# A change to a kernel

A Trainium2 kernel in raw Bass. Each change is traced through the code before it is run; then its result is given, and at the end why.

## The inputs

From the reference program:

~~~python
D_MODEL = 1024
BATCH = 1
SEQ = 256
DEPTH = 1
RW_HEAD_DIM = 64
RW_WIDTH = D_MODEL // 2
RW_HEADS = RW_WIDTH // RW_HEAD_DIM
RW_DECAY_RANK = 64
RW_ICLR_RANK = 64
RW_GATE_RANK = 128
RW_GN_EPS = 64e-5
RET_QK_DIM = 64
RET_QK_WIDTH = D_MODEL // 2
RET_HEADS = RET_QK_WIDTH // RET_QK_DIM
RET_V_DIM = 2 * RET_QK_DIM
RET_V_WIDTH = RET_HEADS * RET_V_DIM
RET_CHUNK = 128
ROPE_BASE = 10000.0
RET_GN_EPS = 1e-5
D_FF = 2816
CONV_WIDTH = 3
RMS_EPS = 1e-6
RW_SIZES = (RW_WIDTH, RW_WIDTH, RW_WIDTH, RW_DECAY_RANK, RW_ICLR_RANK, RW_GATE_RANK)
RET_SIZES = (RET_QK_WIDTH, RET_QK_WIDTH, RET_V_WIDTH, RET_V_WIDTH)
RW_COLS = sum(RW_SIZES)
RET_COLS = sum(RET_SIZES)
IN_SIZES = (RW_COLS, RET_COLS, D_MODEL, D_MODEL)
IN_COLS = sum(IN_SIZES)
D_PLE = 256
D_MIX = 2 * D_MODEL
GM_WIDTH = D_MIX // 2
GM_HEADS = 8
GM_HEAD_DIM = GM_WIDTH // GM_HEADS
GM_CHUNK = 128
SSM_WIDTH = D_MIX - GM_WIDTH
SSM_HEAD_DIM = 64
SSM_HEADS = SSM_WIDTH // SSM_HEAD_DIM
SSM_GROUPS = 2
def setup_inputs(seed=0):
    out = dict(first_inputs(seed))
    for name, value in second_inputs(seed + 1).items():
        if name != "x":
            out[name + "_2"] = value
    return out
def setup_inputs(seed=0):
    import zlib
    import numpy as np
    out = dict(_drawn_inputs(seed))
    spreads = {}
    factors = {'rw_w2': 8.0,
     'rw_lnx_b': 8.0,
     'ffn_conv_b': 6.462,
     'gm_ln_g_2': 5.082,
     'gm_ln_b_2': 35.112,
     'conv_b_2': 5.285,
     'ffn2_norm_2': 2.736,
     'ple_norm_2': 18.365,
     'ple_b_gate_2': 64.0}
    for name, (base, spread) in spreads.items():
        noise = np.random.default_rng([zlib.crc32(name.encode()), seed]).standard_normal(out[name].shape)
        drawn = base * np.exp(spread * noise) if base else spread * noise
        out[name] = jnp.asarray(drawn.astype(out[name].dtype))
    for name, factor in factors.items():
        out[name] = (out[name] * factor).astype(out[name].dtype)
    return out
~~~

## The kernel

This version passes the check below. Parts that the changes do not touch are left out, as marked.

~~~python
from contextlib import ExitStack
import numpy as np
import concourse.bass as bass
from concourse import mybir
F32 = mybir.dt.float32
F32R = mybir.dt.float32r
I32 = mybir.dt.int32
ACT = mybir.ActivationFunctionType
ALU = mybir.AluOpType
AX_X = mybir.AxisListType.X
P = 128
T = 256
D = 1024
KD = D // P
NHALF = T // P
# ... lines 16 to 18 left out
FF = 2816
KF = FF // P
# ... lines 21 to 23 left out
RING = 4
UNIT = 2048
STREAM = (
# ... lines 27 to 31 left out
FIRST = {}
UNITS = 0
for _name, _n in STREAM:
    FIRST[_name] = UNITS
# ... lines 36 to 65 left out
COL = {}
# ... lines 67 to 78 left out
RMS_EPS = 1e-6
# ... lines 80 to 86 left out
def shape_constants():
# ... lines 88 to 106 left out
    for tile in range(4):
        for q in range(2):
            row = np.exp((np.arange(P, dtype=np.float32) + 1) * log_gamma[2 * tile + q])
# ... lines 110 to 114 left out
def two_layers(nc, io, out):
    x_d = io["x"]
# ... lines 117 to 127 left out
    row_w = {
        "mix_out": io["w_out"], "conv_down": io["ffn_w_down"], "ffn1_down": io["ffn1_w_down_2"],
        "mix2_out": io["w_out_2"], "ffn2_down": io["ffn2_w_down_2"], "ple_gate": io["ple_w_gate_2"],
# ... lines 131 to 133 left out
    with ctx:
        def sb(name, shape, dt=F32, scope=ctx):
            return scope.enter_context(nc.sbuf_tensor(name, shape, dt))
# ... lines 137 to 142 left out
        w_hi = sb("w_hi", [P, RING, UNIT], F32R)
        x_hi = sb("x_hi", [P, KD, T], F32R)
        x_lo = sb("x_lo", [P, KD, T], F32R)
# ... lines 146 to 152 stand in the diff
        wr.close()
        w_lo = sb("w_lo", [P, RING, UNIT], F32R)
        nx = ExitStack()
        xn = sb("xn", [P, NHALF, D], F32, nx)
# ... lines 157 to 162 left out
        vr_rm = sb("vr_rm", [P, NHALF, D], F32, m1)
        sg_rm = sb("sg_rm", [P, NHALF, D], F32, m1)
# ... lines 165 to 229 left out
        row_mix = sb("row_mix", [P, D], F32, m1)
# ... lines 231 to 234 left out
        h_hi = sb("h_hi", [P, KF, T], F32R, ff)
        h_lo = sb("h_lo", [P, KF, T], F32R, ff)
# ... lines 237 to 240 left out
        row_ffn = sb("row_ffn", [P, D], F32, ff)
        ff.close()
        m2 = ExitStack()
        y2_hi = sb("y2_hi", [P, 16, T], F32R, m2)
        y2_lo = sb("y2_lo", [P, 16, T], F32R, m2)
# ... lines 246 to 275 left out
        gsig = sb("gsig", [P, NHALF, D], F32, pl)
# ... lines 277 to 279 left out
        pb = [ctx.enter_context(nc.psum_tensor(f"bank{i}", [P, 512], F32)) for i in range(8)]
# ... lines 281 to 284 left out
        def at(n, it, per):
            return n if it is None else it * per + n
        def in_turns(eng, units, body):
            turns = units // TURN if units >= 2 * TURN else 0
# ... lines 289 to 292 left out
            for j in range(TURN * turns, units):
                body(j, None)
        raw_landed = [sem(f"raw_landed{i}") for i in range(RING)]
        hi_split, lo_split, unit_used = sem("hi_split"), sem("lo_split"), sem("unit_used")
        S = sem
        block = ctx.enter_context(nc.Block())
# ... lines 299 to 305 stand in the diff
                dst = w_raw[:, u % RING, :].rearrange("p (k n) -> p k n", k=nk)
                sp.dma_start(dst, src).then_inc(raw_landed[u % RING], 16)
            def columns(name, w, first, nk, width):
                def body(j, it):
                    per_block = KD // nk
                    c = at(first + (j // per_block) * width, it, 4 // per_block * width)
                    k = j % per_block * nk
                    load(FIRST[name] + j, it, nk, w[:, k:k + nk, bass.ds(c, width)])
                in_turns(sp, dict(STREAM)[name], body)
            def pairs(name):
                def body(j, it):
                    load(FIRST[name] + j, it, 8, pair_k[name][j % 2][:, :, bass.ds(at(j // 2 * 256, it, 512), 256)])
                in_turns(sp, 2 * PAIRS, body)
            def rows(name):
                def body(j, it):
                    src = row_w[name][bass.ds(at(j * 256, it, 1024), 256), :]
                    load(FIRST[name] + j, it, 2, src.rearrange("(k p) n -> p k n", p=P))
                in_turns(sp, dict(STREAM)[name], body)
# ... lines 324 to 331 left out
            rows("conv_down")
            pairs("ffn1_up")
            rows("ffn1_down")
            columns("uvz", w_in2_k, 0, 4, 512)
            columns("xbc", w_in2_k, 3 * D, 8, 256)
            rows("mix2_out")
            pairs("ffn2_up")
            rows("ffn2_down")
            rows("ple_gate")
            rows("ple_proj")
            for m in range(NHALF):
                sp.wait_ge(S("out_ready"), m + 1)
                sp.dma_start(out[m * P:(m + 1) * P, :], xn[:, m, :]).then_inc(S("out_stored"), 16)
            sp.wait_ge(S("out_stored"), 32)
        @block.gpsimd
        def _(pool):
# ... lines 348 to 353 stand in the diff
            pool.dma_start(posi[:, :], io["positions"]).then_inc(S("trig_small"), 16)
            pool.dma_start(lvl[:, :, :], kc[:, KIND["level"]:KIND["level"] + LEVELS // 2, :].rearrange(
                "p a (b n) -> p (a b) n", n=CHUNK)).then_inc(S("rw_small"), 16)
# ... lines 357 to 375 stand in the diff
            for j in range(LEVELS):
                if j:
# ... lines 378 to 383 left out
            for i, src in enumerate((q_rm, kr_rm)):
# ... lines 385 to 399 left out
            pool.dma_start(row_mix[:, :], row_of("mix_post")).then_inc(S("mix_row"), 16)
# ... lines 401 to 405 left out
            for m in range(NHALF):
                pool.dma_start(resid[:, m, :], x_d[m * P:(m + 1) * P, :]).then_inc(S("mix_row"), 16)
            def split_hidden(name):
                def body(j, it):
                    p, b = at(j, it, 4), j % 2
                    pool.wait_ge(S(name + "_hid"), at(j + 3, it, 4))
                    pool.tensor_copy(h_hi[:, bass.ds(at(2 * j, it, 8), 2), :],
                                     hid[:, b, :].rearrange("p (i n) -> p i n", i=2)).then_inc(S(name + "_hhi"), 1)
                    pool.wait_ge(S(name + "_hhi"), at(j + 1, it, 4))
                    pool.tensor_tensor(h_lo[:, bass.ds(at(2 * j, it, 8), 2), :],
                                       hid[:, b, :].rearrange("p (i n) -> p i n", i=2),
                                       h_hi[:, bass.ds(at(2 * j, it, 8), 2), :],
# ... lines 418 to 430 stand in the diff
            pool.dma_start(w_dt[:, :, :], w_in2_k[:, :, DT_COL:DT_COL + 16]).then_inc(S("dt_small"), 16)
            for i, name in enumerate(("dt_bias_2", "a_log_2", "d_skip_2")):
# ... lines 433 to 436 left out
            rsqrt(gm_s[:, 22:24], gm_s[:, 18:20], "gm_var", AGAIN["gm_var"][1] + 1, "gm_rt")
            rsqrt(gm_s[:, 30:32], gm_s[:, 26:28], "gm_ms", AGAIN["gm_ms"][1] + 1, "gm_rt")
            rsqrt(dt_s[:, 11, 0, 12:16], dt_s[:, 11, 0, 4:8], "ssm_ms", AGAIN["ssm_ms"][1] + 1, "ssm_rt")
            norm(4)
            split_hidden("ffn2")
            norm(5)
            pool.wait_ge(S("norm_tr"), 24)
# ... lines 444 to 447 left out
            norm(6)
        @block.tensor
        def _(pe):
            def mm3_t(dst, w_slot, c0, x_h, x_l, first, last):
# ... lines 452 to 462 stand in the diff
                    mm.then_inc(unit_used, 1)
            def unit_r(u, it, nk, k0, ktotal, x_h, x_l, banks, part=None):
                if not part:
                    pe.wait_ge(lo_split, at(u + 1, it, 4))
                width = UNIT // nk
                for k in range(nk) if part is None else (part,):
                    for m in range(NHALF):
                        for c in range(width // 512):
                            for n, (x, w) in enumerate(((x_h, w_hi), (x_h, w_lo), (x_l, w_hi))):
                                o = k * width + c * 512
                                mm = pe.matmul(pb[banks[m][c]][:, :], x[:, k0 + k, m * P:(m + 1) * P],
                                               w[:, u % RING, o:o + 512], start=(k0 + k == 0 and n == 0),
                                               stop=(k0 + k == ktotal - 1 and n == 2))
                if part in (None, 3):
                    mm.then_inc(unit_used, 1)
            def fill(step):
                for n in range(BEFORE[step], BEFORE[step] + WEAVE[step]):
                    j, part = divmod(n, 4)
# ... lines 481 to 494 left out
                    if j < 12:
                        b = j // 2 % 2
                        unit_r(u, None, 4, 4 * (j % 2), 8, x_hi, x_lo, ((4 + 2 * b,), (5 + 2 * b,)), part)
                    elif j < 20:
                        unit_t(u, None, 8, x_hi, x_lo, (4 + j % 4,), part)
                    else:
                        unit_t(u, None, 4, yrw_hi, yrw_lo, (4 + 2 * (j - 20), 5 + 2 * (j - 20)), part)
            OUT = ((4, 5), (6, 7))
            def rows(name, ktotal, x_h, x_l, banks=OUT, ready=None):
                for j in range(dict(STREAM)[name]):
# ... lines 505 to 510 stand in the diff
                        for m in range(NHALF):
                            k = 2 * b + i
                            tr = pe.transpose(pb[b][:, i * T + m * P:i * T + (m + 1) * P],
# ... lines 514 to 528 stand in the diff
            def low_rank(first_bank, left, right):
# ... lines 530 to 547 left out
            def by_token(src, first_bank):
                for m in range(NHALF):
                    for t in range(4):
                        tr = pe.transpose(pb[first_bank + m][:, t * P:(t + 1) * P], src[:, t, m * P:(m + 1) * P],
# ... lines 552 to 672 left out
            for b in range(2):
                for i in range(2):
                    for m in range(NHALF):
                        tr = pe.transpose(pb[b][:, i * T + m * P:i * T + (m + 1) * P],
                                          yn[:, m, (2 * b + i) * P:(2 * b + i + 1) * P], ident)
                tr.then_inc(S("rw_yt"), 1)
            fill("yt")
            pe.wait_ge(S("rw_ln"), 4)
            for i, src in enumerate((q_rm, kr_rm)):
                pe.wait_ge(S("ret_rot"), i + 1)
                for b in range(2):
                    for t in (2 * b, 2 * b + 1):
                        for m in range(NHALF):
                            tr = pe.transpose(pb[2 * i + b][:, t % 2 * T + m * P:t % 2 * T + (m + 1) * P],
                                              src[:, m, t * P:(t + 1) * P], ident)
                    tr.then_inc(S("ret_tr"), 1)
# ... lines 689 to 725 left out
            for b in range(4):
                for i in range(2):
                    for m in range(NHALF):
                        k = 2 * b + i
                        tr = pe.transpose(pb[b][:, i * T + m * P:i * T + (m + 1) * P],
                                          sg_rm[:, m, k * P:(k + 1) * P], ident)
                tr.then_inc(S("ret_yt"), 1)
            fill("rest0")
            fill("rest1")
            pe.wait_ge(S("ret_done"), 2)
# ... lines 736 to 762 stand in the diff
            pe.wait_ge(S("dt_wlo"), AGAIN["dt_wlo"][1] + 1)
            for m in range(NHALF):
                for k in range(KD):
                    for n, (x, w) in enumerate(((x_hi, w_dt_hi), (x_hi, w_dt_lo), (x_lo, w_dt_hi))):
                        mm = pe.matmul(pb[4][:, 16 * m:16 * m + 16], x[:, k, m * P:(m + 1) * P], w[:, k, :],
                                       start=(k == 0 and n == 0), stop=(k == KD - 1 and n == 2))
            mm.then_inc(S("dt_mm"), 1)
            pe.wait_ge(S("gm_small"), 48)
            for h in range(8):
                tr = pe.transpose(pb[h // 4][:, h % 4 * P:(h % 4 + 1) * P], ws_raw[:, h, :], ident)
            tr.then_inc(S("gm_wt"), 1)
# ... lines 774 to 792 left out
            for m in range(NHALF):
                for t in range(8):
                    tr = pe.transpose(pb[2 * m + t // 4][:, t % 4 * P:(t % 4 + 1) * P], xbc_f[:, t, m * P:(m + 1) * P],
                                      ident)
                tr.then_inc(S("ssm_tr"), 1)
            pe.wait_ge(S("dt_used"), AGAIN["dt_used"][1] + 1)
            for g in range(2):
                tr = pe.transpose(pb[4][:, g * P:(g + 1) * P], xbc_f[:, 8 + g, 0:P], ident)
            tr.then_inc(S("ssm_tr"), 1)
# ... lines 802 to 833 left out
                    mm.then_inc(S("ssm_y"), 1)
# ... lines 835 to 845 stand in the diff
                for m in range(NHALF):
                    tr = pe.transpose(pb[0][:, k * T + m * P:k * T + (m + 1) * P], p_rm[:, m, k * P:(k + 1) * P], ident)
            tr.then_inc(S("ple_tr"), 1)
            pe.wait_ge(S("ple_lo"), 1)
            rows("ple_proj", 2, p_hi, p_lo, banks=((0, 1), (2, 3)))
        @block.scalar
        def _(act):
            nxt = [0]
            def split(u, it=None):
                act.wait_ge(raw_landed[u % RING], at(16 * (u // RING + 1), it, 16))
                if u >= RING:
                    act.wait_ge(unit_used, at(u - RING + 1, it, 4))
                act.activation(w_hi[:, u % RING, :], w_raw[:, u % RING, :], ACT.Copy).then_inc(hi_split, 1)
            def ahead(u):
                while nxt[0] < min(u + RING, UNITS):
                    split(nxt[0])
                    nxt[0] += 1
            def in_step(name, body):
                def step(j, it):
                    if it is None:
                        ahead(FIRST[name] + j)
                    else:
                        split(FIRST[name] + j + RING - 1, it)
                    body(j, it)
                    if it is not None and j == 3:
                        nxt[0] = FIRST[name] + units // 4 * 4 + RING - 1
# ... lines 872 to 885 stand in the diff
                    act.activation(dst[:, k, :], bank(banks[k // 2], 2)[:, k % 2, :], ACT.Copy,
                                   scale=col(name, k)).then_inc(S(signal), 1)
# ... lines 888 to 894 stand in the diff
            norm_split(0, "mix_pre")
            def rw_copy(j, it):
                act.wait_ge(unit_used, FIRST["rw"] + j + 1)
# ... lines 898 to 901 left out
            in_step("rw", rw_copy)
            ahead(FIRST["ret"] - 1)
# ... lines 904 to 910 left out
            def behind(step):
                done = BEFORE[step] // 4
                while evacuated[0] < done:
                    j = evacuated[0]
                    if j >= 12 or j % 2:
                        act.wait_ge(unit_used, FIRST["ret"] + j + 1)
# ... lines 917 to 930 left out
            act.activation(t2, t1[:, :, :], ACT.Square).then_inc(S("rw_sq"), 1)
# ... lines 932 to 946 left out
            act.activation(e_pos[:, :, :], css[:, :, :], ACT.Exp, scale=-DECAY_SCALE).then_inc(S("rw_e"), 1)
            act.wait_ge(S("rw_e"), 1)
            act.activation(css[:, :, :], css[:, :, :], ACT.Exp, scale=DECAY_SCALE).then_inc(S("rw_e"), 1)
            act.activation(b_f[:, :, :], b_f[:, :, :], ACT.Exp, scale=-DECAY_SCALE).then_inc(S("rw_e"), 1)
# ... lines 951 to 979 left out
            for t in range(4):
                act.wait_ge(S("rw_yt"), t // 2 + 1)
                act.activation(ytmp[:, t, :], bank(t // 2, 2)[:, t % 2, :], ACT.Identity, bias=col("lnx_b", t),
                               scale=col("lnx_w", t)).then_inc(S("rw_ln"), 1)
# ... lines 984 to 1003 left out
            for j in range(4):
                ahead(FIRST["branch_ret"] + j)
# ... lines 1006 to 1022 stand in the diff
                act.wait_ge(unit_used, at(FIRST["conv_up"] + j + 1, it, 4))
                act.wait_ge(S("conv_hid"), at(j // 2 + 1, it, 2))
                for i in range(2):
                    tile = at(22 * side + j // 2 * 2 + i, it, 4)
                    act.activation((cval if side else cgate)[:, b, i, :], bank(j % 4, 2)[:, i, :], ACT.Identity,
                                   bias=cols[:, bass.ds(tile + COL["conv1_b"], 1)],
                                   scale=cols[:, bass.ds(tile + COL["conv1_w"] + 88, 1)]).then_inc(S("conv_tap2"), 1)
                if side:
                    act.wait_ge(S("conv_vfree"), at(j // 2 + 3, it, 2))
# ... lines 1032 to 1039 stand in the diff
                    if j % 2:
                        return
                    b = j // 2 % 2
                    act.wait_ge(unit_used, at(FIRST[name + "_up"] + j + 1, it, 4))
# ... lines 1044 to 1054 stand in the diff
            act.sem_inc(S("uvz_free"), 2)
            ahead(FIRST["uvz"] - 1)
            for j in range(12):
                ahead(FIRST["uvz"] + j)
                if j % 2:
                    act.wait_ge(unit_used, FIRST["uvz"] + j + 1)
# ... lines 1061 to 1065 left out
            for m in range(NHALF):
                act.wait_ge(S("gm_ya"), AGAIN["gm_ya"][1] + m + 1)
                act.activation(vg_rm[:, m, :], u_rm[:, m, :], ACT.Square,
                               accum_out=gm_s[:, 24 + m:25 + m]).then_inc(S("gm_sq"), 1)
            turned_hi(0, "gm_tr", (0, 1, 2, 3), "gm_out", y2_hi, "gm_hi")
            act.wait_ge(S("gm_lo"), 8)
            def xbc_first_tap(j, it):
                act.wait_ge(unit_used, FIRST["xbc"] + j + 1)
                for i in range(2):
                    k = 2 * j + i
                    act.activation(xbc_f[:, k, :], bank(j % 4, 2)[:, i, :], ACT.Identity, bias=col("conv2_b", k),
                                   scale=col("conv2_w", 36 + k)).then_inc(S("xbc_tap3"), 1)
# ... lines 1078 to 1101 left out
            for m in range(NHALF):
                for g in range(2):
                    act.wait_ge(S("ssm_yz"), m + 1)
# ... lines 1105 to 1115 stand in the diff
            act.activation(p_hi[:, :, :], bank(0, 2), ACT.Copy).then_inc(S("ple_hi"), 1)
# ... lines 1117 to 1123 stand in the diff
            def link(ins):
                steps[0] += 1
                ins.then_inc(S("dve_step"), 1)
                dve.wait_ge(S("dve_step"), steps[0])
            def split(u, it=None):
                dve.wait_ge(hi_split, at(u + 1, it, 4))
                dve.tensor_tensor(w_lo[:, u % RING, :], w_raw[:, u % RING, :], w_hi[:, u % RING, :],
                                  ALU.subtract).then_inc(lo_split, 1)
            def ahead(u):
                while nxt[0] < min(u + RING, UNITS):
                    split(nxt[0])
                    nxt[0] += 1
            def in_step(name, body):
                def step(j, it):
                    if it is None:
                        ahead(FIRST[name] + j)
                    else:
                        split(FIRST[name] + j + RING - 1, it)
                    body(j, it)
                    if it is not None and j == 3:
                        nxt[0] = FIRST[name] + units // 4 * 4 + RING - 1
# ... lines 1145 to 1169 stand in the diff
            inv = small[:, SMALL_INV:SMALL_INV + 32]
            for m in range(NHALF):
                ins = dve.tensor_scalar(trig[:, 0, m, :], inv, posf[:, 0, m:m + 1], None, ALU.mult)
            link(ins)
            for i, quarter in enumerate((0.0, 0.25)):
# ... lines 1175 to 1179 left out
                for part in (PI_A, PI_B, PI_C):
                    link(dve.scalar_tensor_tensor(out=rest, in0=turns, scalar=-part, in1=src, op0=ALU.mult, op1=ALU.add))
                    src = rest
                link(dve.tensor_scalar(rest, rest, quarter * TWO_PI, PI_F32, ALU.add, ALU.min))
                ins = dve.tensor_scalar(rest, rest, -PI_F32, None, ALU.max)
                link(ins)
# ... lines 1186 to 1192 stand in the diff
            def shift_mix(j, it):
                dve.wait_ge(S("rw_cp"), j + 1)
# ... lines 1195 to 1201 left out
            in_step("rw", shift_mix)
            ahead(FIRST["ret"] - 1)
# ... lines 1204 to 1210 left out
            def behind(step):
                done = BEFORE[step] // 4
                while 20 + merged_rw[0] < done:
                    j = merged_rw[0]
                    dve.wait_ge(unit_used, FIRST["branch_rw"] + j + 1)
# ... lines 1216 to 1414 left out
            dve.wait_ge(unit_used, FIRST["branch_ret"])
# ... lines 1416 to 1419 left out
            for j in range(4):
                ahead(FIRST["branch_ret"] + j)
                dve.wait_ge(unit_used, FIRST["branch_ret"] + j + 1)
                k = slice(2 * j, 2 * j + 2)
                if j >= 2:
                    dve.wait_ge(S("merged"), j - 1)
                dve.wait_ge(S("merged_rw"), 4)
                link(dve.tensor_tensor(mtmp[:, j % 2, :, :], bank(j, 2), sig_ret[:, k, :], ALU.mult))
# ... lines 1428 to 1453 stand in the diff
            def conv_taps(j, it):
                side, b = j % 2, j // 2 % 2
                c = cval if side else cgate
                free = S("conv_vfree" if side else "conv_gfree")
# ... lines 1458 to 1470 left out
                if side:
                    dve.wait_ge(S("conv_gelu"), at(j // 2 + 1, it, 2))
                    dve.wait_ge(S("conv_vfree"), at(j // 2 + 3, it, 2))
                    dve.wait_ge(S("conv_hlo"), at(j // 2 + 1, it, 2))
# ... lines 1475 to 1482 stand in the diff
                    if j % 2 == 0:
                        return
                    b = j // 2 % 2
                    dve.wait_ge(unit_used, at(FIRST[name + "_up"] + j + 1, it, 4))
                    dve.wait_ge(S(name + "_gfree"), at(j // 2 + 3, it, 2))
                    dve.wait_ge(S(name + "_hlo"), at(j // 2 + 1, it, 2))
# ... lines 1489 to 1507 stand in the diff
            ahead(FIRST["xbc"] - 1)
# ... lines 1509 to 1515 left out
            dve.tensor_scalar(gm_s[:, 18:20], mvar[:, :, 1], RMS_EPS, None, ALU.add).then_inc(S("gm_var"), 1)
# ... lines 1517 to 1569 left out
            dve.tensor_scalar(gm_s[:, 26:28], gm_s[:, 24:26], 1.0 / D, RMS_EPS, ALU.mult, ALU.add).then_inc(S("gm_ms"), 1)
# ... lines 1571 to 1644 left out
            dve.tensor_scalar(dt_s[:, 11, 0, 4:8], dt_s[:, 11, 0, 0:4], 1.0 / 512, RMS_EPS, ALU.mult,
                              ALU.add).then_inc(S("ssm_ms"), 1)
            dve.wait_ge(S("ssm_rt"), AGAIN["ssm_rt"][1] + 1)
            for n in range(4):
# ... lines 1649 to 1660 stand in the diff
            dve.wait_ge(S("ple_small"), 64)
            dve.wait_ge(unit_used, FIRST["ple_proj"])
            for m in range(NHALF):
                for c in range(2):
                    cc = slice(c * 512, (c + 1) * 512)
                    dve.tensor_tensor(gsig[:, m, cc], pb[4 + 2 * m + c][:, :], row_ple[:, cc],
                                      ALU.add).then_inc(S("ple_g"), 1)
            dve.wait_ge(unit_used, UNITS)
            for m in range(NHALF):
                dve.wait_ge(S("ple_sig"), m + 1)
                for c in range(2):
# ... lines 1672 to 1681 stand in the diff
          "ffn_w_down", "p_2", "ffn1_w_gate_2", "ffn1_w_up_2", "ffn1_w_down_2", "w_in_2", "gm_w_s_2", "dt_bias_2",
          "a_log_2", "d_skip_2", "w_out_2", "ffn2_w_gate_2", "ffn2_w_up_2", "ffn2_w_down_2", "ple_w_gate_2",
          "ple_w_proj_2")
def laid_out(inputs):
    arrays = {}
    for name in _NAMES:
# ... lines 1688 to 1693 left out
        elif keep is None:
# ... lines 1695 to 1705 left out
    rows = {"mix_post": "norm_mix_post", "ffn_post": "norm_ffn_post", "gm_ln_g": "gm_ln_g_2", "gm_ln_b": "gm_ln_b_2",
# ... lines 1707 to 1710 left out
def kernel(**inputs):
# ... lines 1712 to 1715 left out
    io = {name: nc.dram_tensor(f"in_{name}", a.shape, mybir.dt.from_np(a.dtype), kind="ExternalInput").ap()
# ... lines 1717 to 1721 left out
~~~

## The check

Each version is built for the chip and then run in the instruction-level simulator with its race detector on. The run must end, and the outputs must be finite and agree with the reference within bounds. A version can fail by a data race, a semaphore race, a deadlock, NaN or inf, wrong values, a read of memory that it has not written, or a refusal by the build. The simulator fills memory that was never written with NaN and refuses most reads of bytes that still belong to an earlier tile.

## Change 1, to the kernel above

~~~diff
--- before.py
+++ after.py
@@ -146,7 +146,7 @@
         resid = sb("resid", [P, NHALF, D])
         cols = sb("cols", [P, NCOL])
         consts = sb("consts", [P, 5, P])
-        norm_s = sb("norm_s", [P, 16])
+        norm_s = sb("norm_s", [P, 32])
         ident = consts[:, 0, :]
         wr = ExitStack()
         w_raw = sb("w_raw", [P, RING, UNIT], F32, wr)
@@ -299,7 +299,7 @@
         @block.sync
         def _(sp):
             for m in range(NHALF):
-                sp.dma_start(resid[:, m, :], x_d[m * P:(m + 1) * P, :]).then_inc(S("x_landed"), 16)
+                sp.dma_start(resid[:, m, :], x_d[m * P:(m + 1) * P, :]).then_inc(S(f"x_landed{m}"), 16)
             def load(u, it, nk, src):
                 if u >= RING:
                     sp.wait_ge(unit_used, at(u - RING + 1, it, 4))
@@ -348,6 +348,12 @@
             kc = io["consts"].rearrange("p (k n) -> p k n", n=P)
             def row_of(name):
                 return io["rows"][ROWS.index(name):ROWS.index(name) + 1, :].to_broadcast([P, D])
+            steps = [0]
+            def link(ins):
+                steps[0] += 1
+                ins.then_inc(S("pool_step"), 1)
+                pool.wait_ge(S("pool_step"), steps[0])
+            link(pool.memset(norm_s[:, 12:16], -0.5))
             pool.dma_start(cols[:, :], io["cols"]).then_inc(S("consts_landed"), 16)
             pool.dma_start(consts[:, :, :], kc[:, 0:5, :]).then_inc(S("consts_landed"), 16)
             pool.dma_start(small[:, :], kc[:, KIND["small"], :]).then_inc(S("trig_small"), 16)
@@ -357,19 +363,14 @@
             pool.dma_start(small_w[0:64, 0, :], io["rw_w2"]).then_inc(S("rw_small"), 16)
             pool.dma_start(small_w[64:128, 0, :], io["rw_a2"]).then_inc(S("rw_small"), 16)
             pool.dma_start(small_w[:, 1, :], io["rw_g2"]).then_inc(S("rw_small"), 16)
-            steps = [0]
-            def link(ins):
-                steps[0] += 1
-                ins.then_inc(S("pool_step"), 1)
-                pool.wait_ge(S("pool_step"), steps[0])
-            link(pool.memset(norm_s[:, 12:16], -0.5))
             def rsqrt(dst, src, ready, count, signal):
                 pool.wait_ge(S(ready), count)
                 pool.tensor_tensor(dst, src, norm_s[:, 12:12 + src.shape[-1]], ALU.pow).then_inc(S(signal), 1)
-            def norm(n):
-                rsqrt(norm_s[:, 6:8], norm_s[:, 2:4], "norm_ms", n + 1, "norm_rt")
-            def post(n):
-                rsqrt(norm_s[:, 6:8], norm_s[:, 2:4], "post_ms", n + 1, "post_rt")
+            def norm(n, post=None):
+                for m in range(NHALF):
+                    if post is not None:
+                        rsqrt(norm_s[:, 24 + m:25 + m], norm_s[:, 22 + m:23 + m], "post_ms", 2 * post + m + 1, "post_rt")
+                    rsqrt(norm_s[:, 6 + m:7 + m], norm_s[:, 2 + m:3 + m], "norm_ms", 2 * n + m + 1, "norm_rt")
             norm(0)
             pool.wait_ge(S("rw_small"), 64)
             pool.wait_ge(S("rw_lt"), 2)
@@ -418,13 +419,11 @@
                                        ALU.subtract).then_inc(S(name + "_hlo"), 1)
                 pool.sem_inc(S(name + "_hlo"), 2)
                 in_turns(pool, PAIRS, body)
-            post(0)
-            norm(1)
+            norm(1, post=0)
             pool.wait_ge(S("norm_tr"), 8)
             pool.dma_start(row_ffn[:, :], row_of("ffn_post")).then_inc(S("ffn_row"), 16)
             split_hidden("conv")
-            post(1)
-            norm(2)
+            norm(2, post=1)
             split_hidden("ffn1")
             norm(3)
             pool.wait_ge(S("norm_tr"), 16)
@@ -452,11 +451,13 @@
                 for n, (w, x) in enumerate(((w_hi, x_h), (w_hi, x_l), (w_lo, x_h))):
                     mm = pe.matmul(dst, w[:, w_slot, c0:c0 + P], x, start=(first and n == 0), stop=(last and n == 2))
                 return mm
-            def unit_t(u, it, nk, x_h, x_l, banks, part=None):
+            def unit_t(u, it, nk, x_h, x_l, banks, part=None, ready=None):
                 if not part:
                     pe.wait_ge(lo_split, at(u + 1, it, 4))
                 tiles = [(c, k) for c in range(UNIT // nk // P) for k in range(nk)]
                 for c, k in tiles if part is None else tiles[4 * part:4 * part + 4]:
+                    if ready and c == 0:
+                        ready(k)
                     mm = mm3_t(pb[banks[c // 2]][:, c % 2 * T:c % 2 * T + T], u % RING, k * (UNIT // nk) + c * P,
                                x_h[:, k, :], x_l[:, k, :], k == 0, k == nk - 1)
                 if part in (None, 3):
@@ -505,6 +506,28 @@
                     if ready:
                         ready(j)
                     unit_r(FIRST[name] + j, None, 2, 2 * j, ktotal, x_h, x_l, banks)
+            def out_rows(name, ktotal, x_h, x_l, ready=None):
+                units = dict(STREAM)[name]
+                u = FIRST[name] + units - 2
+                for j in range(units - 2):
+                    if ready:
+                        ready(j)
+                    unit_r(FIRST[name] + j, None, 2, 2 * j, ktotal, x_h, x_l, OUT)
+                if ready:
+                    ready(units - 1)
+                pe.wait_ge(lo_split, u + 2)
+                for m in range(NHALF):
+                    for k in range(4):
+                        k_all = 2 * units - 4 + k
+                        for c in range(2):
+                            for n, (x, w) in enumerate(((x_h, w_hi), (x_h, w_lo), (x_l, w_hi))):
+                                o = k % 2 * D + c * 512
+                                mm = pe.matmul(pb[OUT[m][c]][:, :], x[:, k_all, m * P:(m + 1) * P],
+                                               w[:, (u + k // 2) % RING, o:o + 512], start=False,
+                                               stop=(k == 3 and n == 2))
+                    if m == 0:
+                        mm.then_inc(S("half_out"), 1)
+                mm.then_inc(unit_used, 2)
             def turn_normed(src, signal):
                 for b in range(4):
                     for i in range(2):
@@ -514,15 +537,21 @@
                                               src[:, m, k * P:(k + 1) * P], ident)
                     tr.then_inc(S(signal), 1)
             def norm(n):
-                pe.wait_ge(S("norm_xn"), 2 * n + 2)
-                turn_normed(xn, "norm_tr")
-                pe.wait_ge(S("norm_lo"), 8 * n + 8)
+                for m in range(NHALF):
+                    pe.wait_ge(S("norm_xn"), 2 * n + m + 1)
+                    for k in range(KD):
+                        tr = pe.transpose(pb[k // 2][:, k % 2 * T + m * P:k % 2 * T + (m + 1) * P],
+                                          xn[:, m, k * P:(k + 1) * P], ident)
+                        if m and k % 2:
+                            tr.then_inc(S("norm_tr"), 1)
+            def normed(n):
+                return lambda k: pe.wait_ge(S("norm_lo"), 8 * n + max(k + 1, 2))
             pe.wait_ge(S("consts_landed"), 32)
             norm(0)
             for j in range(7):
                 if j >= 4:
                     pe.wait_ge(S("rw_cp"), j - 3)
-                unit_t(FIRST["rw"] + j, None, 8, x_hi, x_lo, (j % 4,))
+                unit_t(FIRST["rw"] + j, None, 8, x_hi, x_lo, (j % 4,), ready=None if j else normed(0))
             pe.wait_ge(S("rw_small"), 64)
             pe.wait_ge(S("rw_lora"), 2)
             pe.wait_ge(S("rw_pm"), 14)
@@ -736,27 +765,28 @@
             for j in range(4):
                 unit_t(FIRST["branch_ret"] + j, None, 8, yret_hi, yret_lo, (j,))
             pe.wait_ge(S("merged_lo"), 4)
-            rows("mix_out", 8, x_hi, x_lo)
+            out_rows("mix_out", 8, x_hi, x_lo)
             def blocks(name, free):
                 def body(j, it):
                     b = j // 2 % 2
                     if j % 2 == 0:
                         pe.wait_ge(S(free), at(j // 2 + 1, it, 2))
                     unit_r(FIRST[name] + j, it, 4, 4 * (j % 2), 8, x_hi, x_lo, ((4 + 2 * b,), (5 + 2 * b,)))
+                pe.wait_ge(S("norm_lo"), 32)
                 in_turns(pe, 12, body)
-            def up_pairs(name, taken_gate, taken_val):
+            def up_pairs(name, taken_gate, taken_val, n):
                 def body(j, it):
                     pe.wait_ge(S(taken_val if j % 2 else taken_gate), at(j // 2 + 1, it, 2))
-                    unit_t(FIRST[name] + j, it, 8, x_hi, x_lo, (j % 4,))
+                    unit_t(FIRST[name] + j, it, 8, x_hi, x_lo, (j % 4,), ready=None if j else normed(n))
                 in_turns(pe, 2 * PAIRS, body)
             def hidden_ready(name):
                 return lambda j: pe.wait_ge(S(name + "_hlo"), j + 3)
             norm(1)
-            up_pairs("conv_up", "conv_gfree", "conv_vfree")
-            rows("conv_down", KF, h_hi, h_lo, ready=hidden_ready("conv"))
+            up_pairs("conv_up", "conv_gfree", "conv_vfree", 1)
+            out_rows("conv_down", KF, h_hi, h_lo, ready=hidden_ready("conv"))
             norm(2)
-            up_pairs("ffn1_up", "ffn1_gfree", "ffn1_hid")
-            rows("ffn1_down", KF, h_hi, h_lo, ready=hidden_ready("ffn1"))
+            up_pairs("ffn1_up", "ffn1_gfree", "ffn1_hid", 2)
+            out_rows("ffn1_down", KF, h_hi, h_lo, ready=hidden_ready("ffn1"))
             norm(3)
             blocks("uvz", "uvz_free")
             pe.wait_ge(S("uvz_free"), 8)
@@ -835,11 +865,12 @@
             pe.wait_ge(S("ssm_yn"), 4)
             turn_normed(y_rm, "ssm_ytr")
             pe.wait_ge(S("ssm_lo"), 8)
-            rows("mix2_out", 16, y2_hi, y2_lo)
+            out_rows("mix2_out", 16, y2_hi, y2_lo)
             norm(4)
-            up_pairs("ffn2_up", "ffn2_gfree", "ffn2_hid")
-            rows("ffn2_down", KF, h_hi, h_lo, ready=hidden_ready("ffn2"))
+            up_pairs("ffn2_up", "ffn2_gfree", "ffn2_hid", 4)
+            out_rows("ffn2_down", KF, h_hi, h_lo, ready=hidden_ready("ffn2"))
             norm(5)
+            pe.wait_ge(S("norm_lo"), 48)
             rows("ple_gate", 8, x_hi, x_lo)
             pe.wait_ge(S("ple_small"), 64)
             for k in range(2):
@@ -872,14 +903,29 @@
                 units = dict(STREAM)[name]
                 ahead(FIRST[name] - 1)
                 in_turns(act, units, step)
-            def run_ahead(name):
-                for j in range(dict(STREAM)[name]):
+            def run_ahead(name, but=0):
+                for j in range(dict(STREAM)[name] - but):
                     ahead(FIRST[name] + j)
-            def norm(n, ready):
-                ready()
+            def norm(n):
                 for m in range(NHALF):
-                    act.activation(xn[:, m, :], resid[:, m, :], ACT.Square,
-                                   accum_out=norm_s[:, m:m + 1]).then_inc(S("norm_ss"), 1)
+                    out_squares(n, m)
+                    for c in range(2):
+                        if n:
+                            act.wait_ge(S("resid_done"), 4 * (n - 1) + 2 * m + c + 1)
+                        else:
+                            act.wait_ge(S(f"x_landed{m}"), 16)
+                        act.activation(xn[:, m, c * 512:(c + 1) * 512], resid[:, m, c * 512:(c + 1) * 512], ACT.Square,
+                                       scale=1.0 / 32, accum_out=norm_s[:, 16 + 2 * m + c:17 + 2 * m + c]
+                                       ).then_inc(S("norm_ss"), 1)
+            OUT_LAST = (FIRST["conv_up"], FIRST["ffn1_up"])
+            def out_squares(n, m):
+                if n not in (1, 2):
+                    return
+                act.wait_ge(S("half_out"), n) if m == 0 else act.wait_ge(unit_used, OUT_LAST[n - 1])
+                for c in range(2):
+                    act.activation(xn[:, m, c * 512:(c + 1) * 512], pb[4 + 2 * m + c][:, :], ACT.Square,
+                                   scale=1.0 / 32, accum_out=norm_s[:, 8 + 2 * m + c:9 + 2 * m + c]
+                                   ).then_inc(S("post_sq"), 1)
             def turned_hi(base, turned, banks, name, dst, signal):
                 for k in range(8):
                     act.wait_ge(S(turned), base + k // 2 + 1)
@@ -888,7 +934,7 @@
             def norm_split(n, name):
                 turned_hi(4 * n, "norm_tr", (0, 1, 2, 3), name, x_hi, "norm_hi")
             ahead(-1)
-            norm(0, lambda: act.wait_ge(S("x_landed"), 32))
+            norm(0)
             act.wait_ge(S("ret_trig"), 1)
             act.activation(trig[:, 4:6, :, :], trig[:, 2:4, :, :], ACT.Sin).then_inc(S("ret_sin"), 1)
             act.wait_ge(S("consts_landed"), 32)
@@ -1006,17 +1052,9 @@
                 act.wait_ge(S("merged"), j + 1)
                 act.activation(x_hi[:, 2 * j:2 * j + 2, :], merged[:, 2 * j:2 * j + 2, :],
                                ACT.Copy).then_inc(S("merged_hi"), 1)
-            run_ahead("mix_out")
-            def post(n, last):
-                act.wait_ge(unit_used, last)
-                for m in range(NHALF):
-                    for c in range(2):
-                        act.activation(xn[:, m, c * 512:(c + 1) * 512], pb[4 + 2 * m + c][:, :], ACT.Square,
-                                       accum_out=norm_s[:, 8 + 2 * m + c:9 + 2 * m + c]).then_inc(S("post_sq"), 1)
-            def resid_done(n):
-                return lambda: act.wait_ge(S("resid_done"), n)
-            post(0, FIRST["conv_up"])
-            norm(1, resid_done(1))
+            run_ahead("mix_out", 1)
+            norm(1)
+            ahead(FIRST["conv_up"] - 1)
             norm_split(1, "ffn_pre")
             def conv_first_tap(j, it):
                 side, b = j % 2, j // 2 % 2
@@ -1032,8 +1070,7 @@
                     act.activation(gate[:, b, :].rearrange("p (i n) -> p i n", i=2), cgate[:, b, :, :],
                                    ACT.Gelu_apprx_tanh).then_inc(S("conv_gelu"), 1)
             in_step("conv_up", conv_first_tap)
-            run_ahead("conv_down")
-            post(1, FIRST["ffn1_up"])
+            run_ahead("conv_down", 1)
             def swiglu_gate(name):
                 act.sem_inc(S(name + "_gfree"), 2)
                 def body(j, it):
@@ -1044,11 +1081,13 @@
                     act.wait_ge(S(name + "_hid"), at(j // 2 + 1, it, 2))
                     act.activation(gate[:, b, :], pb[j % 4][:, :], ACT.Silu).then_inc(S(name + "_gfree"), 1)
                 in_step(name + "_up", body)
-                run_ahead(name + "_down")
-            norm(2, resid_done(2))
+                run_ahead(name + "_down", 1)
+            norm(2)
+            ahead(FIRST["ffn1_up"] - 1)
             norm_split(2, "ffn1")
             swiglu_gate("ffn1")
-            norm(3, resid_done(3))
+            norm(3)
+            ahead(FIRST["uvz"] - 1)
             norm_split(3, "mix2")
             act.wait_ge(S("dt_small"), 64)
             act.activation(w_dt_hi[:, :, :], w_dt[:, :, :], ACT.Copy).then_inc(S("dt_whi"), 1)
@@ -1105,11 +1144,13 @@
                     act.activation(xs_rm[:, m, g * 512:(g + 1) * 512], y_rm[:, m, g * 512:(g + 1) * 512], ACT.Square,
                                    accum_out=dt_s[:, 11, 0, 2 * m + g:2 * m + g + 1]).then_inc(S("ssm_sq"), 1)
             turned_hi(0, "ssm_ytr", (0, 1, 2, 3), "ssm", y2_hi[:, 8:16, :], "ssm_hi")
-            run_ahead("mix2_out")
-            norm(4, resid_done(4))
+            run_ahead("mix2_out", 1)
+            norm(4)
+            ahead(FIRST["ffn2_up"] - 1)
             norm_split(4, "ffn2")
             swiglu_gate("ffn2")
-            norm(5, resid_done(5))
+            norm(5)
+            ahead(FIRST["ple_gate"] - 1)
             norm_split(5, "ple")
             run_ahead("ple_gate")
             act.wait_ge(S("ple_tr"), 1)
@@ -1117,7 +1158,7 @@
             for m in range(NHALF):
                 act.wait_ge(S("ple_g"), 2 * m + 2)
                 act.activation(gsig[:, m, :], gsig[:, m, :], ACT.Sigmoid).then_inc(S("ple_sig"), 1)
-            norm(6, resid_done(6))
+            norm(6)
         @block.vector
         def _(dve):
             nxt, steps = [0], [0]
@@ -1145,25 +1186,28 @@
                 units = dict(STREAM)[name]
                 ahead(FIRST[name] - 1)
                 in_turns(dve, units, step)
-            def run_ahead(name):
-                for j in range(dict(STREAM)[name]):
+            def run_ahead(name, but=0):
+                for j in range(dict(STREAM)[name] - but):
                     ahead(FIRST[name] + j)
-            def norm_scale(n):
-                dve.wait_ge(S("norm_ss"), 2 * n + 2)
-                dve.tensor_scalar(norm_s[:, 2:4], norm_s[:, 0:2], 1.0 / D, RMS_EPS, ALU.mult,
-                                  ALU.add).then_inc(S("norm_ms"), 1)
-                dve.wait_ge(S("norm_rt"), n + 1)
-                for m in range(NHALF):
-                    dve.tensor_scalar(xn[:, m, :], resid[:, m, :], norm_s[:, 6 + m:7 + m], None,
-                                      ALU.mult).then_inc(S("norm_xn"), 1)
+            def norm_scale(n, m):
+                dve.wait_ge(S("norm_ss"), 4 * n + 2 * m + 2)
+                dve.scalar_tensor_tensor(out=norm_s[:, 2 + m:3 + m], in0=norm_s[:, 16 + 2 * m:17 + 2 * m], scalar=RMS_EPS,
+                                         in1=norm_s[:, 17 + 2 * m:18 + 2 * m], op0=ALU.add,
+                                         op1=ALU.add).then_inc(S("norm_ms"), 1)
+                dve.wait_ge(S("norm_rt"), 2 * n + m + 1)
+                dve.tensor_scalar(xn[:, m, :], resid[:, m, :], norm_s[:, 6 + m:7 + m], None,
+                                  ALU.mult).then_inc(S("norm_xn"), 1)
             def turned_lo(base, hi, banks, name, dst_hi, dst, signal):
                 for k in range(8):
                     dve.wait_ge(S(hi), base + k // 2 * 2 + 2)
                     dve.scalar_tensor_tensor(out=dst[:, k, :], in0=bank(banks[k // 2], 2)[:, k % 2, :],
                                              scalar=col(name, k), in1=dst_hi[:, k, :], op0=ALU.mult,
                                              op1=ALU.subtract).then_inc(S(signal), 1)
-            def norm(n, name):
-                norm_scale(n)
+            def norm(n, name, out, next_unit):
+                for m in range(NHALF):
+                    out(m)
+                    norm_scale(n, m)
+                ahead(next_unit - 1)
                 turned_lo(8 * n, "norm_hi", (0, 1, 2, 3), name, x_hi, x_lo, "norm_lo")
             dve.wait_ge(S("trig_small"), 32)
             link(dve.tensor_copy(posf[:, 0, :], posi[:, :]))
@@ -1186,7 +1230,7 @@
             dve.tensor_scalar(trig[:, 0, :, :], trig[:, 0, :, :], 0.0, None, ALU.add).then_inc(S("ret_trig"), 1)
             dve.wait_ge(S("consts_landed"), 32)
             ahead(-1)
-            norm(0, "mix_pre")
+            norm(0, "mix_pre", lambda m: None, 0)
             link(dve.memset(cmask[:, :, :], 1.0))
             dve.memset(cmask[:, :, :].rearrange("p a (c n) -> p (a c) n", n=CHUNK)[:, :, 0:1], 0.0)
             dve.memset(psh_flat[:, :].rearrange("p (g n) -> p g n", g=4)[:, :, 0:1], 0.0).then_inc(S("rw_init"), 1)
@@ -1428,26 +1472,27 @@
                 dve.tensor_tensor(merged[:, k, :], merged[:, k, :], mtmp[:, j % 2, :, :], ALU.add).then_inc(S("merged"), 1)
                 dve.wait_ge(S("merged_hi"), j + 1)
                 dve.tensor_tensor(x_lo[:, k, :], merged[:, k, :], x_hi[:, k, :], ALU.subtract).then_inc(S("merged_lo"), 1)
-            run_ahead("mix_out")
-            def post(n, row, row_sem, landed):
-                dve.wait_ge(S("post_sq"), 4 * n + 4)
-                four = norm_s[:, 8:12].rearrange("p (m c) -> p m c", c=2)
-                link(dve.tensor_tensor(norm_s[:, 0:2], four[:, :, 0], four[:, :, 1], ALU.add))
-                dve.tensor_scalar(norm_s[:, 2:4], norm_s[:, 0:2], 1.0 / D, RMS_EPS, ALU.mult,
-                                  ALU.add).then_inc(S("post_ms"), 1)
-                dve.wait_ge(S("post_rt"), n + 1)
-                dve.wait_ge(S(row_sem), landed)
-                for m in range(NHALF):
+            run_ahead("mix_out", 1)
+            def out_normed(n, last, row, row_sem, landed):
+                def out(m):
+                    dve.wait_ge(S("post_sq"), 4 * n + 2 * m + 2)
+                    dve.scalar_tensor_tensor(out=norm_s[:, 22 + m:23 + m], in0=norm_s[:, 8 + 2 * m:9 + 2 * m],
+                                             scalar=RMS_EPS, in1=norm_s[:, 9 + 2 * m:10 + 2 * m], op0=ALU.add,
+                                             op1=ALU.add).then_inc(S("post_ms"), 1)
+                    dve.wait_ge(S("post_rt"), 2 * n + m + 1)
+                    dve.wait_ge(S(row_sem), landed)
                     for c in range(2):
                         cc = slice(c * 512, (c + 1) * 512)
                         ins = dve.scalar_tensor_tensor(out=xn[:, m, cc], in0=pb[4 + 2 * m + c][:, :],
-                                                       scalar=norm_s[:, 6 + m:7 + m], in1=row[:, cc],
+                                                       scalar=norm_s[:, 24 + m:25 + m], in1=row[:, cc],
                                                        op0=ALU.mult, op1=ALU.mult)
                     link(ins)
-                    ins = dve.tensor_tensor(resid[:, m, :], resid[:, m, :], xn[:, m, :], ALU.add)
-                ins.then_inc(S("resid_done"), 1)
-            post(0, row_mix, "mix_row", 48)
-            norm(1, "ffn_pre")
+                    for c in range(2):
+                        cc = slice(c * 512, (c + 1) * 512)
+                        dve.tensor_tensor(resid[:, m, cc], resid[:, m, cc], xn[:, m, cc],
+                                          ALU.add).then_inc(S("resid_done"), 1)
+                return out
+            norm(1, "ffn_pre", out_normed(0, FIRST["conv_up"], row_mix, "mix_row", 48), FIRST["conv_up"])
             dve.sem_inc(S("conv_gfree"), 2)
             dve.sem_inc(S("conv_vfree"), 2)
             dve.sem_inc(S("conv_hid"), 2)
@@ -1475,8 +1520,7 @@
                     dve.tensor_tensor(hid[:, b, :], gate[:, b, :], cval[:, b, :, :].rearrange("p i n -> p (i n)"),
                                       ALU.mult).then_inc(S("conv_hid"), 1)
             in_step("conv_up", conv_taps)
-            run_ahead("conv_down")
-            post(1, row_ffn, "ffn_row", 16)
+            run_ahead("conv_down", 1)
             def swiglu_mul(name):
                 dve.sem_inc(S(name + "_hid"), 2)
                 def body(j, it):
@@ -1489,19 +1533,18 @@
                     dve.tensor_tensor(hid[:, b, :], pb[j % 4][:, :], gate[:, b, :],
                                       ALU.mult).then_inc(S(name + "_hid"), 1)
                 in_step(name + "_up", body)
-                run_ahead(name + "_down")
-            def add_out(scale, last):
-                dve.wait_ge(unit_used, last)
-                for m in range(NHALF):
+                run_ahead(name + "_down", 1)
+            def add_out(n, scale, last):
+                def out(m):
+                    dve.wait_ge(S("half_out"), n) if m == 0 else dve.wait_ge(unit_used, last)
                     for c in range(2):
                         r = resid[:, m, c * 512:(c + 1) * 512]
-                        ins = dve.scalar_tensor_tensor(out=r, in0=pb[4 + 2 * m + c][:, :], scalar=scale, in1=r,
-                                                       op0=ALU.mult, op1=ALU.add)
-                ins.then_inc(S("resid_done"), 1)
-            norm(2, "ffn1")
+                        dve.scalar_tensor_tensor(out=r, in0=pb[4 + 2 * m + c][:, :], scalar=scale, in1=r, op0=ALU.mult,
+                                                 op1=ALU.add).then_inc(S("resid_done"), 1)
+                return out
+            norm(2, "ffn1", out_normed(1, FIRST["ffn1_up"], row_ffn, "ffn_row", 16), FIRST["ffn1_up"])
             swiglu_mul("ffn1")
-            add_out(0.5, FIRST["uvz"])
-            norm(3, "mix2")
+            norm(3, "mix2", add_out(3, 0.5, FIRST["uvz"]), FIRST["uvz"])
             dve.wait_ge(S("dt_whi"), AGAIN["dt_whi"][1] + 1)
             dve.tensor_tensor(w_dt_lo[:, :, :], w_dt[:, :, :], w_dt_hi[:, :, :], ALU.subtract).then_inc(S("dt_wlo"), 1)
             run_ahead("uvz")
@@ -1649,12 +1692,10 @@
                 y = y_rm[:, n // 2, n % 2 * 512:(n % 2 + 1) * 512]
                 dve.tensor_scalar(y, y, dt_s[:, 11, 0, 12 + n:13 + n], None, ALU.mult).then_inc(S("ssm_yn"), 1)
             turned_lo(0, "ssm_hi", (0, 1, 2, 3), "ssm", y2_hi[:, 8:16, :], y2_lo[:, 8:16, :], "ssm_lo")
-            run_ahead("mix2_out")
-            add_out(1.0, FIRST["ffn2_up"])
-            norm(4, "ffn2")
+            run_ahead("mix2_out", 1)
+            norm(4, "ffn2", add_out(4, 1.0, FIRST["ffn2_up"]), FIRST["ffn2_up"])
             swiglu_mul("ffn2")
-            add_out(0.5, FIRST["ple_gate"])
-            norm(5, "ple")
+            norm(5, "ple", add_out(5, 0.5, FIRST["ple_gate"]), FIRST["ple_gate"])
             run_ahead("ple_gate")
             dve.wait_ge(S("ple_hi"), 1)
             dve.tensor_tensor(p_lo[:, :, :], bank(0, 2), p_hi[:, :, :], ALU.subtract).then_inc(S("ple_lo"), 1)
@@ -1672,10 +1713,12 @@
                     cc = slice(c * 512, (c + 1) * 512)
                     ins = dve.tensor_tensor(gsig[:, m, cc], pb[2 * m + c][:, :], gsig[:, m, cc], ALU.mult)
                 link(ins)
-                ins = dve.tensor_tensor(resid[:, m, :], resid[:, m, :], gsig[:, m, :], ALU.add)
-            ins.then_inc(S("resid_done"), 1)
-            norm_scale(6)
-            for m in range(NHALF):
+                for c in range(2):
+                    cc = slice(c * 512, (c + 1) * 512)
+                    dve.tensor_tensor(resid[:, m, cc], resid[:, m, cc], gsig[:, m, cc],
+                                      ALU.add).then_inc(S("resid_done"), 1)
+            for m in range(NHALF):
+                norm_scale(6, m)
                 dve.wait_ge(S("norm_xn"), 2 * 6 + m + 1)
                 dve.tensor_tensor(xn[:, m, :], xn[:, m, :], row_fin[:, :], ALU.mult).then_inc(S("out_ready"), 1)
 _NAMES = ("x", "positions", "w_in", "rw_w2", "rw_a2", "rw_g2", "w_branch_rw", "w_branch_ret", "w_out", "ffn_w_up",
~~~

### Trace

1. Hunks in order.
- `norm_s` grows from 16 to 32 columns.
- `x_landed` becomes `x_landed0` and `x_landed1`.
- Pool: the `-0.5` memset moves up, and `norm(n, post)` runs per half on columns 2, 3, 6, 7, 22–25.
- PE: `unit_t` gains `ready`. `out_rows` handles the last two units half by half, with `half_out` and `unit_used` +2. `norm` transposes per half. `normed(n)` gives waits per k.
- PE callers: `up_pairs` takes n, and `blocks` and `ple_gate` wait on `norm_lo`.
- ACT: `run_ahead(name, but)`, squares per half and per 512 columns scaled by 1/32, and `out_squares`.
- DVE: `norm_scale(n, m)`, `out_normed` and `add_out(n, ...)` as closures, and four `resid_done` per norm. The final norm runs per half.

2. Columns of `norm_s`. Resid partials sit at 16+2m+c = 16..19, output partials at 8..11, and mean squares at 2, 3 and 22, 23. Roots sit at 6, 7 and 24, 25, and the constant at 12..15. None overlap, and all are below 32. In `norm` the pool reads `norm_s[:, 12:12 + src.shape[-1]]` with width 1. The memset is linked before any `rsqrt`. Growth is 64 bytes.

3. Arithmetic. `ACT.Square` with `scale=1.0 / 32` gives x²/1024, so two accumulations added together are the mean over D = 1024. DVE computes (p0 + `RMS_EPS`) + p1, the old quantity. In0 and in1 are [P,1] SBUF operands from partition 0 and the scalar is an immediate, so no two inputs start in different quadrants.

4. `out_rows` indices. For `mix_out`, units = 4 and u = FIRST+2. The loop does j = 0, 1 (k 0..3), and the tail does k_all = 8-4+k = 4..7. Slot is (u + k//2) % 4, and offset is k%2*1024 + c*512, equal to `unit_r` with nk = 2. For `conv_down`, units = 11, the loop ends at k = 17 and the tail covers 18..21. For `mix2_out`, units = 8 and the tail covers 12..15. `start=False` is right because k = 0 was in the first unit. `pe.wait_ge(lo_split, u + 2)` covers both units. `ready(units - 1)` waits for the last hidden pair, which implies the one before.

5. Can the +2 on `unit_used` starve a splitter? With `but=1` the last call is `ahead(FIRST+units-2)`, which splits through FIRST+units+1. That split needs `unit_used` ≥ FIRST+units-2, reached after the loop part. Unit FIRST+units+2 would need FIRST+units-1, which now arrives only with the +2. That split belongs to `ahead(next_unit - 1)`, placed after the squares and scales on both ACT and DVE. The tail needs splits only through FIRST+units-1, already made. SP loads wait on the same counts and stall only until the tail ends. No cycle. The jump skips a value, but `wait_ge` accepts it, and both increments come from PE in order.

6. `half_out`. It rises at `mix_out`, `conv_down`, `ffn1_down`, `mix2_out`, `ffn2_down`: 1..5. ACT waits 1 and 2 for n = 1, 2; DVE's `add_out(3..5)` waits 3, 4, 5. The increment is on the last m = 0 matmul, and the Trainium skill's TensorE page states matmuls complete in program order, so banks 4 and 5 are final. PE then writes banks 6 and 7 while readers use 4 and 5, so no bank is shared.

7. ACT against DVE on PSUM in `out_normed`. DVE reads bank 4+2m+c after `post_sq` 4n+2m+2 (2, 4, then 6, 8). ACT next touches PSUM in `out_squares(n, 1)`, on banks 6 and 7, after waiting for `resid_done`, which follows DVE's reads of 4 and 5. DVE reads 6 and 7 only after ACT's two squares there. Closed.

8. `resid_done`. Each of norms 1..6 adds 4. ACT waits 4*(n-1)+2m+c+1: for n = 1, 1..4; for n = 3, 9..12; for n = 6, 21..24. The final section also increments per c, giving 21..24. ACT overwrites xn[m, c] only after the add that read xn[m, c] has completed. `norm_scale` then reads resid[m] on DVE: is its same-engine write complete? `norm_ss` 4n+2m+2 comes from ACT, which waited for both adds, so yes.

9. DVE/pool handshake. For n = 1, DVE raises `post_ms` 1, waits `post_rt` 1, raises `norm_ms` 3, waits `norm_rt` 3, then `post_ms` 2 and `norm_ms` 4. The pool loop waits post 2*0+0+1 = 1, norm 2*1+0+1 = 3, post 2, norm 4: same order. For post = 1 it waits `post_ms` 3 and 4, and DVE waits `post_rt` 2n+m+1 = 3, 4. For n = 3 there is no post on either side. No crossing.

10. PE transposes. `norm_xn` 2n+m+1 guards each half. `norm_tr` rises at m = 1 for odd k: four per norm, as `turned_hi(4 * n)` and the pool's 8, 16, 24 require. PE order makes the m = 0 part complete too. Old reads of banks 0–3 were ordered before the preceding stages, by `merged_lo` 4 or `ssm_lo` 8 or by the up-stage consumers.

11. Early start of `up_pairs`. Unit j = 0 writes bank 0, which holds transposed k = 0, 1. Does k = 0 overwrite data still being read? `max(k + 1, 2)` waits for `norm_lo` 8n+2, and each lo waits for its pair of `norm_hi`, so both ACT and DVE have left bank 0. At c = 0, k = 7, the wait is 8n+8, so banks 1–3 are free before j = 1. Inside a dynamic loop the constants are simply met again. `blocks` waits 32 = 8*3+8 and `ple_gate` 48 = 8*5+8.

12. x_hi and x_lo. PE at k reads slices whose hi pair and lo are complete, while ACT and DVE write later slices. Disjoint.

13. x landing. Each half has its own DMA semaphore and a wait of 16. DVE reads resid in norm 0 only after `norm_ss`, so it is covered. The later reload is covered by `mix_row` 48 before the first DVE add; its own guards are unprinted and unchanged.

14. xn is now written while PE still multiplies the m = 1 half of an output. Does xn share bytes with h_hi, y2_hi or other operands of that matmul? xn lives in `nx`, and the lines between it and `m1`, `ff` and `m2` are left out, so its overlap cannot be decided. `AGAIN` is also unprinted: if it reused `post_ms` (end 2, now 4) counts would shift. No printed line shows either.

15. Last stage. `norm_scale(6, m)` waits `norm_ss` 26, 28, `norm_rt` 13, 14, then the multiply waits `norm_xn` 13, 14. `out_ready` reaches 1 and 2. The pool's `norm(6)` matches.

16. Weighing. Every printed count, bank and slot closes. The riskiest new access is DVE and ACT reading banks 4 and 5 while PE continues in 6 and 7. It is closed by `mm.then_inc(S("half_out"), 1)` with in-order matmul completion. The remaining doubt is the unseen memory sharing of xn, which would show as a data race. The forecast is a pass.

Verdict before the run: it passes the check (chance of passing: 82 in 100).

### Result

The version passed the check.

## Why change 1 passed

A near version deadlocked:

~~~text
DeadlockException: Deadlock detected!
simulate(): machine quiescent with 55 timeline(s) still parked — deadlock:
  core 0 I-4150: parked on SemWait { wait: SyncWait { sync_type: semaphore, id: 150, ant_name: Some("norm_xn"), wait_mode: sem_ge_imm, wait_value: Some(5), wait_reg: None }, receive_overhead_ns: 29 }
  core 0 I-6965: parked on DeviceAc
~~~

From that version to this one:

~~~diff
--- before.py
+++ after.py
@@ -1521,5 +1521,5 @@
                                       ALU.mult).then_inc(S("conv_hid"), 1)
             in_step("conv_up", conv_taps)
-            run_ahead("conv_down")
+            run_ahead("conv_down", 1)
             def swiglu_mul(name):
                 dve.sem_inc(S(name + "_hid"), 2)
~~~

The easiest place to break is the agreement between the ACT and DVE split schedules. ACT runs `run_ahead("conv_down", 1)`. With 11 units, its last call is `ahead` of unit 9, so it splits through unit 12, which is `ffn1_up` unit 1. Its next split is in `ahead(FIRST["ffn1_up"] - 1)`, after `norm(2)`.

In the near version DVE ran `run_ahead("conv_down")`, whose last call reaches unit 13, `ffn1_up` unit 2. That split waits for `hi_split` at `FIRST["ffn1_up"] + 3`. ACT raises it only after `norm(2)`, and there ACT waits for `resid_done` 5. DVE raises that in `out_normed`, after the split it is stuck on: a cycle.

PE already had the splits its tail needs, so it finishes `conv_down` and parks in `norm(2)` on `norm_xn` 2*2+0+1 = 5. That is the value in the message. The message names PE's wait; the ACT and DVE pair is derived from the code.

In this version the argument 1 stops DVE at unit 12 too. Both engines place unit 13 after the half-by-half norm. The rule comes from the code: DVE must not wait for a `hi_split` that ACT issues only after a wait on DVE's later work.

On a chip. No chip run of this version is shown, and a pass in the simulator leaves that open.

The trace in hindsight. The forecast was right. Step 5 decided it: the last split is `FIRST+units+1`, and the next sits after the squares and scales on both engines. It tested starvation through `unit_used` and never set DVE's `hi_split` wait against ACT's place in its own queue, which is the cycle the near version met. Step 14 rested on left-out lines: the place of `xn` and the contents of `AGAIN`. The pass settles both for the simulator: no race and no shifted count appeared. Step 13 also left the guards of the `resid` reload to unprinted lines.

To carry over. When a norm is split so that ACT waits on DVE's result part-way through, compare how many units each engine's `run_ahead` splits before it, and check that DVE waits for no `hi_split` that ACT issues only afterwards.
